# A change to a kernel

A Trainium2 kernel in raw Bass. Each change is traced through the code before it is run; then its result is given, and at the end why.

## The inputs

From the reference program:

~~~python
D_MODEL = 1024
BATCH = 1
SEQ = 1024
DEPTH = 1
CHUNK = 64
Q_BLOCK = 128
A_HEADS = 8
A_HEAD_DIM = 64
B_Q_HEADS = 16
B_KV_HEADS = 2
B_GROUP = B_Q_HEADS // B_KV_HEADS
B_HEAD_DIM = 64
WINDOW = 128
WINDOW_CHUNKS = WINDOW // CHUNK
NUM_BUCKETS = 32
MAX_DISTANCE = 128
TOTAL_HEADS = A_HEADS + B_Q_HEADS
D_FF = 4 * D_MODEL
DEEPNORM_ALPHA = (2 * DEPTH) ** 0.25
DEEPNORM_BETA = (8 * DEPTH) ** -0.25
LN_EPS = 1e-5
NEG_INF = -1e30
A_QK_WIDTH = A_HEADS * 2 * A_HEAD_DIM
A_V_WIDTH = A_HEADS * 2 * A_HEAD_DIM
B_Q_WIDTH = B_Q_HEADS * B_HEAD_DIM
B_KV_WIDTH = B_KV_HEADS * B_HEAD_DIM
IN_WIDTH = 2 * A_QK_WIDTH + A_V_WIDTH + B_Q_WIDTH + 2 * B_KV_WIDTH + 2 * D_MODEL
kernel_name = 'hybrid_diffattn_swa_sink_gated_deepnorm'
_drawn_inputs = setup_inputs
def setup_inputs(seed: int = 0) -> dict:
    key = jax.random.key(seed)
    ks = jax.random.split(key, 24)
    nrm = jax.random.normal
    f_in = D_MODEL ** -0.5
    col_scale = jnp.concatenate([
        jnp.ones((2 * A_QK_WIDTH,)), jnp.full((A_V_WIDTH,), DEEPNORM_BETA),
        jnp.ones((B_Q_WIDTH + B_KV_WIDTH,)), jnp.full((B_KV_WIDTH,), DEEPNORM_BETA),
        jnp.ones((2 * D_MODEL,))]) * f_in
    return {
        'x': nrm(ks[0], (BATCH, SEQ, D_MODEL)),
        'ln_in_g': 1.0 + 0.02 * nrm(ks[1], (D_MODEL,)),
        'ln_in_b': 0.02 * nrm(ks[2], (D_MODEL,)),
        'rel_bias': 0.5 * nrm(ks[3], (NUM_BUCKETS, TOTAL_HEADS)),
        'w_in': nrm(ks[4], (DEPTH, D_MODEL, IN_WIDTH)) * col_scale,
        'lambda_q1': 0.1 * nrm(ks[5], (DEPTH, A_HEAD_DIM)),
        'lambda_k1': 0.1 * nrm(ks[6], (DEPTH, A_HEAD_DIM)),
        'lambda_q2': 0.1 * nrm(ks[7], (DEPTH, A_HEAD_DIM)),
        'lambda_k2': 0.1 * nrm(ks[8], (DEPTH, A_HEAD_DIM)),
        'subln_g': 1.0 + 0.02 * nrm(ks[9], (DEPTH, 2 * A_HEAD_DIM)),
        'sinks': 0.5 * nrm(ks[10], (DEPTH, B_Q_HEADS)),
        'w_branch_a': nrm(ks[11], (DEPTH, A_V_WIDTH, D_MODEL)) * (DEEPNORM_BETA * A_V_WIDTH ** -0.5),
        'w_branch_b': nrm(ks[12], (DEPTH, B_Q_WIDTH, D_MODEL)) * (DEEPNORM_BETA * B_Q_WIDTH ** -0.5),
        'w_out': nrm(ks[13], (DEPTH, D_MODEL, D_MODEL)) * (DEEPNORM_BETA * f_in),
        'ln1_g': 1.0 + 0.02 * nrm(ks[14], (DEPTH, D_MODEL)),
        'ln1_b': 0.02 * nrm(ks[15], (DEPTH, D_MODEL)),
        'w_ff1': nrm(ks[16], (DEPTH, D_MODEL, D_FF)) * (DEEPNORM_BETA * f_in),
        'w_ff2': nrm(ks[17], (DEPTH, D_FF, D_MODEL)) * (DEEPNORM_BETA * D_FF ** -0.5),
        'ln2_g': 1.0 + 0.02 * nrm(ks[18], (DEPTH, D_MODEL)),
        'ln2_b': 0.02 * nrm(ks[19], (DEPTH, D_MODEL)),
    }
def setup_inputs(seed=0):
    import zlib
    import numpy as np
    out = dict(_drawn_inputs(seed))
    spreads = {}
    factors = {'lambda_q1': 200.0,
     'lambda_k1': 5.041,
     'lambda_q2': 7.362,
     'lambda_k2': 8.0,
     'subln_g': 26.971,
     'sinks': 200.0,
     'w_branch_b': 14.882,
     'ln1_g': 7.881,
     'ln1_b': 7.885,
     'ln2_g': 24.738,
     'ln2_b': 24.024}
    for name, (base, spread) in spreads.items():
        noise = np.random.default_rng([zlib.crc32(name.encode()), seed]).standard_normal(out[name].shape)
        drawn = base * np.exp(spread * noise) if base else spread * noise
        out[name] = __import__('jax').numpy.asarray(drawn.astype(out[name].dtype))
    for name, factor in factors.items():
        out[name] = (out[name] * factor).astype(out[name].dtype)
    return out
~~~

## The kernel

This version passes the check below. Parts that the changes do not touch are left out, as marked.

~~~python
import math
from contextlib import ExitStack
import numpy as np
import concourse.bass as bass
from concourse import mybir
F32 = mybir.dt.float32
F32R = mybir.dt.float32r
ALU = mybir.AluOpType
ACT = mybir.ActivationFunctionType
P = 128
SEQ = 1024
DM = 1024
KT = DM // P
NT = SEQ // P
HALF = 512
CHUNK = 64
# ... lines 17 to 19 left out
B_PAIRS = B_HEADS // 2
# ... lines 21 to 23 left out
ALPHA = 2.0 ** 0.25
# ... lines 25 to 27 left out
SCALE = HD ** -0.5
# ... lines 29 to 31 left out
TILES = ([(k, h) for h in range(A_HEADS) for k in ("qa", "ka", "va")]
         + [("kb", 0), ("vb", 0)] + [("qb", j) for j in range(B_PAIRS)]
         + [(kind, c) for kind in ("gb", "mb", "ga", "ma") for c in range(KT)]
         + [("ff", n) for n in range(2 * FF_STEPS)])
TILE = {t: n for n, t in enumerate(TILES)}
FF0 = TILE[("ff", 0)]
FREED_BY_ACT = ("va", "vb", "ga", "gb")
# ... lines 39 to 41 left out
B_STEPS = B_PAIRS // 2 * NT
FIRST = 3
ORDER = [(_n, _half) for _half in range(2) for _n in range(FIRST)]
for _n, (_kind, _i) in enumerate(TILES):
    if _n < FIRST:
        continue
    if _kind != "qb":
        ORDER += [(_n, 0), (_n, 1)]
    elif _i % 2 == 0:
        ORDER += [(_n, 0), (_n + 1, 0), (_n, 1), (_n + 1, 1)]
POS = {o: g for g, o in enumerate(ORDER)}
LAST = [max(POS[(_n, 0)], POS[(_n, 1)]) for _n in range(len(TILES))]
B_GROUP = POS[(TILE[("qb", 0)], 1)]
def freed(kind_by_act, group):
    return sum((TILES[ORDER[g][0]][0] in FREED_BY_ACT) == kind_by_act for g in range(group + 1))
def count_of(kinds, group):
    return sum(TILES[ORDER[g][0]][0] in kinds for g in range(group + 1))
MLP_FREED = freed(False, 2 * FF0 - 1)
BATCHES = []
for _h in range(A_HEADS):
    for _i in range(NT):
        if _i > 0:
            BATCHES += [("pa", _h, _i - 1, b) for b in range(1 + (_i - 1) // 4)]
        elif _h > 0:
            BATCHES += [("pa", _h - 1, NT - 1, b) for b in range(2)]
        if _i == 1:
            BATCHES += [("va", _h, b) for b in range(2)]
BATCHES += [("pa", A_HEADS - 1, NT - 1, b) for b in range(2)]
BATCHES += [("vb", 0, b) for b in range(2)]
BATCHES += [("pb", s, b) for s in range(B_STEPS) for b in range(2 if s % NT else 1)]
BATCHES += [(kind, t, b) for kind in ("ya", "h1") for t in range(NT) for b in range(2)]
BATCH = {b: n for n, b in enumerate(BATCHES)}
# ... lines 74 to 79 stand in the diff
FF_ORDER = [(0, 0), (0, 1), (1, 1), (1, 0)]
U_SLOT = [0, 2, 3, 5]
PRODUCTS, QUARTER = 7, 4
PER_STEP = PRODUCTS * QUARTER
RING0 = 2 * NT
# ... lines 85 to 87 left out
U_TAIL = {(n, half): b for b, (n, half) in zip((0, 1, 2, 3, 4, 5, 6, 11), [(n + t, half) for n in (0, 2) for t, half in FF_ORDER])}
W2_TAIL = [7, 12, 9, 14]
def program(nc, x, ln_in_g, ln_in_b, rel_bias, w_in, lambda_q1, lambda_k1, lambda_q2, lambda_k2, subln_g, sinks,
# ... lines 91 to 96 left out
    with ExitStack() as ctx:
# ... lines 98 to 113 left out
        ident = sb("ident", [P, P])
# ... lines 115 to 117 left out
        ROWS = (slice(0, HD), slice(HD, P))
# ... lines 119 to 121 left out
        w_third = [y[1][:, 4 + part, :].rearrange("p (t c) -> p t c", t=KT) for part in range(2)]
# ... lines 123 to 126 left out
        pT_b = [[t[:, slot, 0:768] for t in y] for slot in (3, 6)]
        q_b = [t[:, 0:2, :].rearrange("p h (j q) -> p h j q", j=2) for t in y]
        s_b = mix[:, 0:2, :].rearrange("p s k -> p (s k)")[:, 0:1568].rearrange("p (s c k) -> p s c k", s=2, c=4)
# ... lines 130 to 146 left out
        (u, w2), (u_full, w2_full) = (
            [[t[:, :, :].rearrange("p s k -> p (s k)")[:, at:at + PRODUCTS * HALF].rearrange("p (s q) -> p s q", s=PRODUCTS) for t in pair]
             for at in (0, PRODUCTS * HALF)] for pair in (y, y_full))
# ... lines 150 to 172 left out
        neg_mean = small[:, 248:252]
        sink_b, neg_sink = (small[:, 160 + 16 * n:176 + 16 * n].rearrange("p (g c) -> p g c", c=4) for n in range(2))
        mx4, neg_max4, sums4, inv4 = (small[:, 192 + 8 * n:200 + 8 * n].rearrange("p (s c) -> p s c", s=2) for n in range(4))
        sq_sum = small[:, 72:136].rearrange("p (t h) -> p t h", h=A_HEADS)
        std = small[:, 256:260]
# ... lines 178 to 183 stand in the diff
        table_loaded = sem("table_loaded")
        gb_loaded = sem("gb_loaded")
        gb_turned = sem("gb_turned")
        h_turned = sem("h_turned")
        h_hi = sem("h_hi")
# ... lines 189 to 208 left out
        tr_hi = sem("tr_hi")
        tr_lo = sem("tr_lo")
        scores_done = sem("scores_done")
        scores_read = sem("scores_read")
# ... lines 213 to 216 left out
        pb_scaled = sem("pb_scaled")
# ... lines 218 to 272 left out
        def w_tile(n, part):
            return w_third[part] if n == FIRST - 1 else w[part][:, n % 2]
# ... lines 275 to 279 left out
        def w_source(kind, n):
            cols = {"qa": Q_A, "ka": K_A, "va": V_A, "kb": K_B, "vb": V_B, "ga": G_A, "gb": G_B}
            if kind == "qb":
                src = w_in[0].rearrange("(t p) c -> p t c", p=P)
                return [(w_raw[:, :, g * HD:(g + 1) * HD],
                         src[:, :, Q_B + (n + 8 * g) * HD:Q_B + (n + 8 * g + 1) * HD]) for g in range(2)]
# ... lines 286 to 289 left out
            if kind in cols:
                src = w_in[0, :, cols[kind] + n * P:cols[kind] + (n + 1) * P]
            elif kind == "ma":
                src = w_branch_a[0, :, n * P:(n + 1) * P]
            else:
                src = w_ff1[0, :, n * P:(n + 1) * P]
            src = src.rearrange("(t p) c -> p t c", p=P)
            return [(w_raw[:, g * 4:g * 4 + 4, :], src[:, g * 4:g * 4 + 4, :]) for g in range(2)]
# ... lines 298 to 300 left out
        def probs_tiles(batch):
# ... lines 302 to 305 left out
            if kind == "pb":
# ... lines 307 to 309 left out
                return [(j, p_b[:, s % 2, HALF + j * P:HALF + (j + 1) * P]) for j in range(2)]
            if kind in ("ya", "h1"):
                _, t, b = batch
                return [(n, res[:, t, (4 * b + n) * P:(4 * b + n + 1) * P]) for n in range(4)]
            src = vT
# ... lines 315 to 321 stand in the diff
                return [(pT[i % 2][part][:, 4 * b:4 * b + c, :], bank[:, 0:c, :])]
# ... lines 323 to 329 stand in the diff
            if kind == "vb":
                tiles = slice(4 * batch[2], 4 * batch[2] + 4)
                return ([(v_main[part].rearrange("p t (g e) -> p t g e", e=HD)[:, tiles, 0:3:2, :], bank.rearrange("p t (g e) -> p t g e", g=2))]
                        + [(v_side[part][g * HD:(g + 1) * HD, tiles, g * HD:(g + 1) * HD], bank[CHUNK:P, :, g * HD:(g + 1) * HD]) for g in range(2)])
            _, t, b = batch
            dst = hT if kind == "h1" else y
            return [(dst[part][:, 4 * b:4 * b + 4, t * P:(t + 1) * P], bank[:, :, :])]
        @block.sync
        def _(sp):
            def load_weights(n):
                if n >= 1:
                    sp.wait_ge(w_lo_done, n)
                for dst, src in w_source(*TILES[n]):
                    sp.dma_start(dst, src).then_inc(raw_loaded, 16)
            def constants(signal, *pairs):
                for dst, src in pairs:
                    sp.dma_start(dst, src).then_inc(signal, 16)
# ... lines 347 to 349 left out
            for t in range(NT):
                sp.dma_start(res[:, t, :], x[0, t * P:(t + 1) * P, :]).then_inc(x_loaded[t], 16)
                if t == 1:
                    constants(gb_loaded, (ident[:, :], identity), (gb_rows[0:KT], by_tile(ln_in_g)), (gb_rows[KT:2 * KT], by_tile(ln_in_b)))
# ... lines 354 to 366 left out
            def skewed(head, first, n):
                return bass.AP(bias_rows.tensor, head * P * LINE + NEAR + first, [[LINE - 1, P], [1, n]])
            def load_bias_a(h):
                if h >= 2:
                    sp.wait_ge(scores_read, SCORE[("a", h - 1, 0, 0, 0)])
# ... lines 372 to 375 left out
            def load_bias_b(g):
# ... lines 377 to 380 left out
                if g >= 2:
                    sp.wait_ge(scores_read, SCORE[("b", g - 1, 0, 0, 0)])
# ... lines 383 to 385 left out
            for n in range(2, FF0):
# ... lines 387 to 422 left out
                if kind == "ma" and i == 0:
                    sp.wait_ge(scores_read, SCORE[("b", B_STEPS // NT - 1, NT - 1, 1, 0)] + 1)
# ... lines 425 to 444 left out
            def load_w2(s, row):
# ... lines 446 to 449 left out
                at = s * 2 + row
                src = ff2[:, bass.ds(at if isinstance(s, int) else sp.snap(at), 1), :]
                sp.dma_start(w2_full[:, 5 * row:5 * row + 2, :], src.rearrange("p n (h c) -> p (n h) c", h=2)).then_inc(w2_loaded[row], 16)
# ... lines 453 to 496 left out
        def _(pe):
            def three(bank, lhs, rhs, start, stop):
                pe.matmul(bank, lhs[0], rhs[0], start=start, stop=False)
                pe.matmul(bank, lhs[0], rhs[1], start=False, stop=False)
                return pe.matmul(bank, lhs[1], rhs[0], start=False, stop=stop)
            def group(n, half, kts=range(KT)):
                g = POS[(n, half)]
                if kts[0] == 0:
                    pe.wait_ge(w_lo_done, n + 1)
                    if g >= 2:
                        act = TILES[ORDER[g - 2][0]][0] in FREED_BY_ACT
                        pe.wait_ge(freed_act if act else freed_dve, freed(act, g - 2))
                right = y if TILES[n][0] in ("ma", "mb") else hT
                for t in kts:
                    mm = three(GEMM[g % 2][:, :], [w_tile(n, part)[:, t, :] for part in range(2)],
                               [a[:, t, half * HALF:(half + 1) * HALF] for a in right], t == 0, t == KT - 1)
                    if n == FF0 - 1 and half == 1 and t < KT - 1:
                        mm.then_inc(y_freed, 1)
                if kts[-1] == KT - 1:
                    mm.then_inc(gemm_done, 1)
# ... lines 517 to 534 stand in the diff
            pe.wait_ge(gb_loaded, 3 * 16)
            pe.transpose(PV[:, 0:2 * KT], gb_rows, ident[0:2 * KT, 0:2 * KT]).then_inc(gb_turned, 1)
            def turn_tokens(n):
                half, kt = n // KT, n % KT
                if n >= 4:
                    pe.wait_ge(h_full_done, n - 3)
                for t in range(4):
                    if kt == 0:
                        pe.wait_ge(ln_done, 4 * half + t + 1)
                    mm = pe.transpose(TURN[n % 4][:, t * P:(t + 1) * P], res[:, 4 * half + t, kt * P:(kt + 1) * P], ident[:, :])
                mm.then_inc(h_turned, 1)
# ... lines 546 to 548 left out
            pe.matmul(SC[0][0:A_HEADS + B_HEADS, 0:LINE], table, onehot, start=True, stop=True).then_inc(line_done, 1)
            for n in range(KT):
# ... lines 551 to 553 left out
                group(0, 0, [n])
            for kt in (0, 4):
                group(1, 0, range(kt, kt + 4))
                for n in range(2):
                    turn_tokens(KT + kt // 2 + n)
            for kt in range(0, KT, 2):
                group(2, 0, range(kt, kt + 2))
                turn_tokens(KT + 4 + kt // 2)
            for kt in range(KT):
                pe.wait_ge(*turned_lo(KT + kt))
                group(0, 1, [kt])
            for n in (1, 2):
                group(n, 1)
            pe.wait_ge(line_sb_done, 1)
            def attend_a(h, i):
                n = h * NT + i
                pe.wait_ge(tr_lo, max(BATCH[("pa", h, i, i // 4)], BATCH[("va", h, 1)]) + 1)
                if n:
                    pe.wait_ge(pv_read, n)
                for t in range(i + 1):
                    pe.matmul(PV[:, 0:2 * P], pT[i % 2][0][:, t, :], v_a[:, t, :, :], start=t == 0, stop=False)
                    mm = pe.matmul(PV[:, 0:P], pT[i % 2][1][:, t, :], v_a[:, t, 0, :], start=False, stop=t == i)
                mm.then_inc(pv_done, 1)
            for h in range(A_HEADS):
                at = 0
                for i in range(NT):
# ... lines 580 to 582 left out
                    def block_a(c, i=i):
                        keys = slice(c * HALF, min((c + 1) * HALF, (i + 1) * P))
                        for m in range(2):
                            unit = SCORE[("a", h, i, m, c)]
                            if unit >= 3:
                                pe.wait_ge(scores_read, unit - 2)
                            for part in range(2):
                                mm = pe.matmul(SC[unit % 3][:, 0:keys.stop - keys.start], q_a[h % 2][m][part][:, i * P:(i + 1) * P],
                                               k_a[h % 2][m][:, keys], start=part == 0, stop=part == 1)
                            mm.then_inc(scores_done, 1)
# ... lines 593 to 595 left out
                    for piece in range(HALVES[i]):
                        group(*ORDER[6 * (h + 1) + at // 2], range(at % 2 * 4, at % 2 * 4 + 4))
                        at += 1
                        if piece == 0:
# ... lines 600 to 605 left out
                                    pe.wait_ge(probs_ready, probs_count(step - 1) + b + 1)
                                    transposes(("pa", (step - 1) // NT, (step - 1) % NT, b))
                            if step >= 2:
                                attend_a((step - 2) // NT, (step - 2) % NT)
                            if i == 1:
# ... lines 611 to 618 stand in the diff
                if i % 4 == 0:
                    pe.wait_ge(freed_dve, freed(False, POS[(TILE[("qb", 2 * g + 1)], half)]))
# ... lines 621 to 629 stand in the diff
                pe.wait_ge(tr_lo, BATCH[("pb", s, 1 if i else 0)] + 1)
                if s == 0:
                    pe.wait_ge(v_zero, 2)
                    pe.wait_ge(pv_read, A_HEADS * NT)
                else:
                    pe.wait_ge(ob_read, s)
                values = [[t[:, i, 0:P] for t in v_main], [t[:, i, CHUNK:192] for t in v_main]]
                if i:
                    values.append([t[:, i - 1, :] for t in v_side])
                for n, v in enumerate(values):
# ... lines 640 to 647 stand in the diff
                    pe.wait_ge(probs_ready, probs_count(A_HEADS * NT))
                    for b in range(2):
                        transposes(("pa", A_HEADS - 1, NT - 1, b))
                    attend_a(A_HEADS - 1, NT - 2)
                    continue
                if s == 1:
                    group_b(1)
                    attend_a(A_HEADS - 1, NT - 1)
                    pe.wait_ge(freed_act, freed(True, LAST[TILE[("vb", 0)]]))
# ... lines 657 to 669 stand in the diff
                for c in range(KT):
                    if kind == "a":
                        pe.wait_ge(y_rows, c + 1)
                        for b in range(2):
                            transposes(("ya", c, b))
                    for half in range(2):
                        if kind == "a" or c >= 2:
                            group(TILE[("g" + kind, c)], half)
                if kind == "a":
                    pe.wait_ge(tr_lo, BATCH[("ya", NT - 1, 1)] + 1)
                else:
                    pe.wait_ge(yb_lo, KT)
                for c in range(KT):
                    for half in range(2):
                        group(TILE[("m" + kind, c)], half)
            for at, n in enumerate(WO_ORDER):
                pe.wait_ge(merged_lo, 2 * n + 2)
                pe.wait_ge(*wo_split(n))
                for g in range(4):
                    t, half = g // 2, g % 2
                    mm = three(RING[g][:, :], [a[:, n, t * P:(t + 1) * P] for a in hT],
                               [a[:, n, half * HALF:(half + 1) * HALF] for a in y], at == 0, at == KT - 1)
                    if at == KT - 1:
                        mm.then_inc(ring_done, 1)
# ... lines 694 to 698 left out
            for t in range(2, NT):
                for half in range(2):
                    pe.wait_ge(ring_read, ring - 3)
                    for n in range(KT):
                        mm = three(RING[ring % 4][:, :], [a[:, n, t * P:(t + 1) * P] for a in hT],
                                   [a[:, n, half * HALF:(half + 1) * HALF] for a in y], n == 0, n == KT - 1)
                    mm.then_inc(ring_done, 1)
# ... lines 706 to 709 left out
            def hidden(s, k, kts=range(KT)):
                n, half = FF_ORDER[k]
                if kts[0] == 0:
# ... lines 713 to 716 left out
                for t in kts:
                    mm = three(GEMM[k % 2][:, :], [a[:, n, t, :] for a in w],
                               [a[:, t, half * HALF:(half + 1) * HALF] for a in hT], t == 0, t == KT - 1)
                if kts[-1] == KT - 1:
                    mm.then_inc(gemm_done, 1)
# ... lines 722 to 732 left out
            def last_result():
                pe.wait_ge(w2_lo, FAST * PRODUCTS + 8)
                for g in range(2 * NT):
# ... lines 736 to 739 left out
                    for n in range(4):
                        mm = three(RING8[g % 6][:, :], [a[:, U_TAIL[n, t // 4], t % 4 * P:(t % 4 + 1) * P] for a in y_block],
                                   [a[:, W2_TAIL[n] + half, :] for a in y_block], n == 0, n == 3)
                    mm.then_inc(ring_done, 1)
            pe.wait_ge(tr_lo, BATCH[("h1", 3, 1)] + 1)
# ... lines 745 to 747 left out
            pe.wait_ge(tr_lo, BATCH[("h1", NT - 1, 1)] + 1)
            for piece in range(1, 4):
                hidden(0, piece)
            result(0)
            with pe.Fori(1, FAST) as s:
                for piece in range(4):
                    hidden(s, piece)
                result(s)
            for s in (FAST, FAST + 1):
                for piece in range(4):
                    hidden(s, piece)
            last_result()
        @block.scalar
        def _(act):
# ... lines 762 to 770 left out
            def batch_hi(batch, scale=1.0):
                act.wait_ge(tr_done, BATCH[batch] + 1)
                for dst, src in batch_views(batch, 0):
                    ins = act.activation(dst, src, ACT.Copy, scale=scale)
                ins.then_inc(tr_hi, 1)
            def group_hi(n, half):
# ... lines 777 to 780 left out
                src = GEMM[g % 2][:, :]
                if kind == "qa":
                    for m in range(2):
                        ins = act.activation(q_a[h % 2][m][0][ROWS[m], cols], src[ROWS[m]], ACT.Copy, scale=SCALE)
                    ins.then_inc(qk_hi, 1)
                elif kind == "ka":
                    for m in range(2):
                        ins = act.activation(k_a[h % 2][m][ROWS[m], cols], src[ROWS[m]], ACT.Copy)
                    ins.then_inc(qk_hi, 1)
                elif kind == "qb":
                    act.activation(q_b[0][:, half, h % 2, :], src, ACT.Copy, scale=SCALE).then_inc(qk_hi, 1)
                elif kind == "kb":
                    act.activation(k_b[0][:, cols], src, ACT.Copy).then_inc(qk_hi, 1)
                elif kind in ("va", "vb"):
                    act.activation(vT[:, cols], src, ACT.Copy).then_inc(freed_act, 1)
                else:
                    act.activation(res[:, h, cols], src, ACT.Sigmoid).then_inc(freed_act, 1)
            def double_queries(h):
                act.wait_ge(qk_hi, count_of(("qa", "ka", "kb", "qb"), POS[(TILE[("qa", h)], 1)]))
                for m in range(2):
                    hi = q_a[h % 2][m][0]
                    ins = act.activation(hi[ROWS[1 - m]], hi[ROWS[m]].bitcast(F32), ACT.Copy)
                ins.then_inc(q_doubled, 1)
# ... lines 804 to 828 left out
            for n in range(KT):
# ... lines 830 to 833 left out
                if n == 3:
                    act.wait_ge(line_done, 1)
                    act.activation(line_sb, SC[0][0:A_HEADS + B_HEADS, 0:LINE], ACT.Copy).then_inc(line_sb_done, 1)
# ... lines 837 to 878 left out
            for h in range(A_HEADS):
                at = 0
                for i in range(NT):
# ... lines 882 to 884 left out
                    for piece in range(HALVES[i]):
                        done = ORDER[6 * (h + 1) + at // 2] if at % 2 else None
                        if done and i != 1:
                            group_hi(*done)
                        at += 1
                        if piece == 0:
# ... lines 891 to 906 left out
            def yb_high(c, rows_read):
                act.wait_ge(scores_done, SCORE[("b", rows_read // NT, rows_read % NT, 1, 0)] + 1)
                act.wait_ge(ob_read, (c // 2 + 1) * NT)
                act.activation(y[0][:, c, :], res[:, c, :], ACT.Copy).then_inc(yb_hi, 1)
            def gate_raw(n, half):
                act.wait_ge(gemm_done, POS[(n, half)] + 1)
                act.activation(res[:, TILES[n][1], half * HALF:(half + 1) * HALF], GEMM[POS[(n, half)] % 2][:, :], ACT.Copy).then_inc(freed_act, 1)
            def o_rows_b(s):
# ... lines 915 to 925 stand in the diff
                    e = act.activation(s_b[:, slot, c, first:193], s_b[:, slot, c, first:193], ACT.Exp,
                                       bias=neg_max4[:, slot, c:c + 1], accum_out=sums4[:, slot, c:c + 1])
                e.then_inc(exp_done, 1)
                if s == 0:
# ... lines 930 to 935 stand in the diff
                    act.wait_ge(side_zero, 2)
                    for b in range(2):
                        batch_hi(("vb", 0, b))
                    out_rows(A_HEADS * NT - 1, A_HEADS - 1, NT - 1)
                    store_rows(A_HEADS * NT - 1)
# ... lines 941 to 949 stand in the diff
                if s == B_STEPS - 4:
# ... lines 951 to 957 stand in the diff
            o_rows_b(B_STEPS - 1)
            gate_raw(TILE[("gb", 1)], 1)
            def out_hi(n):
                act.wait_ge(wo_loaded[n], 16)
                if n < KT - 1:
# ... lines 963 to 966 left out
            for kind in ("b", "a"):
                for c in range(KT):
# ... lines 969 to 971 left out
                    elif c >= 2:
                        act.wait_ge(ob_read, B_STEPS)
# ... lines 974 to 979 left out
                    if kind == "a":
                        act.wait_ge(tr_lo, BATCH[("ya", c, 1)] + 1)
# ... lines 982 to 1046 left out
            def u_tail_high(piece):
                b = U_TAIL[piece // 4 * 2 + FF_ORDER[piece % 4][0], FF_ORDER[piece % 4][1]]
                hidden_cut(FAST, piece, y_block_full[1][:, b, :])
                act.wait_ge(freed_dve, MLP_FREED + 4 * FAST + piece + 1)
# ... lines 1051 to 1062 left out
            for piece in (5, 6, 7):
                u_tail_high(piece)
# ... lines 1065 to 1067 left out
        def _(pool):
            splits = [0]
            def split_weights(upto):
                while splits[0] <= min(upto, len(TILES) - 1):
                    n = splits[0]
                    pool.wait_ge(w_hi_done, n + 1)
                    for at in range(0, KT, 2):
                        ins = pool.tensor_tensor(w_tile(n, 1)[:, at:at + 2], w_raw[:, at:at + 2, :], w_tile(n, 0)[:, at:at + 2].bitcast(F32), ALU.subtract)
                    ins.then_inc(w_lo_done, 1)
# ... lines 1077 to 1087 left out
            for n in [*range(KT - 1), *range(KT, 2 * KT)]:
                kt, cols = n % KT, slice(n // KT * HALF, (n // KT + 1) * HALF)
                pool.wait_ge(h_hi, n + 1)
                for at in range(0, HALF, HALF // 2):
                    half_cols = slice(cols.start + at, cols.start + at + HALF // 2)
                    ins = pool.tensor_tensor(hT[1][:, kt, half_cols], h_full[:, n % 4, at:at + HALF // 2], hT[0][:, kt, half_cols].bitcast(F32), ALU.subtract)
                ins.then_inc(h_lo, 1)
# ... lines 1095 to 1098 left out
            for n in range(FIRST, TILE[("qb", 1)] + 1):
                if n == TILE[("vb", 0)]:
# ... lines 1101 to 1105 left out
            def set_sink(s):
                pool.tensor_copy(s_b[:, s % 2, :, 192:193], sink_b[:, s // NT, :].unsqueeze(2)).then_inc(sink_set, 1)
            pool.wait_ge(tr_done, BATCH[("pa", A_HEADS - 1, NT - 2, 1)] + 1)
            set_sink(0)
            set_sink(1)
            for s in range(B_STEPS):
                slot = s % 2
                pool.wait_ge(inv_ready, A_HEADS * NT + s + 1)
                if s == 0:
                    pool.wait_ge(tr_done, BATCH[("pa", A_HEADS - 1, NT - 1, 1)] + 1)
                if s >= 2:
                    pool.wait_ge(tr_done, BATCH[("pb", s - 2, 1 if (s - 2) % NT else 0)] + 1)
                if s % NT:
                    pool.tensor_tensor(p_b[:, slot, HALF:768].rearrange("p (c k) -> p c k", c=4), s_b[:, slot, :, 0:CHUNK],
                                       inv4[:, slot, :].unsqueeze(2).broadcast_to([P, 4, CHUNK]), ALU.mult)
                pool.tensor_tensor(p_b[:, slot, 0:HALF].rearrange("p (c k) -> p c k", c=4), s_b[:, slot, :, CHUNK:192],
                                   inv4[:, slot, :].unsqueeze(2).broadcast_to([P, 4, P]), ALU.mult).then_inc(pb_scaled, 1)
                if s == 0:
                    pool.wait_ge(pv_done, A_HEADS * NT)
                    for part in range(2):
                        pool.memset(v_main[part][:, :, HD:P].bitcast(F32), 0.0).then_inc(v_zero, 1)
                if s + 2 < B_STEPS:
# ... lines 1128 to 1132 left out
            for n in WO_POOL:
                pool.wait_ge(wo_hi, WO_ORDER.index(n) + 1)
                for at in range(0, DM, HALF):
                    ins = pool.tensor_tensor(y[1][:, n, at:at + HALF], mix[:, n % 4, at:at + HALF], y[0][:, n, at:at + HALF].bitcast(F32), ALU.subtract)
                ins.then_inc(wo_lo[0], 1)
            pool.wait_ge(ln_in_scaled, 2)
            for t in range(ROWS_DVE, NT):
                pool.wait_ge(res_loaded[t], 16)
                for at in range(0, DM, HALF):
                    ins = pool.tensor_tensor(res[:, t, at:at + HALF], res[:, t, at:at + HALF], ln_in[0][:, at:at + HALF], ALU.mult)
                ins.then_inc(h_gained[1], 1)
                pool.wait_ge(h_gained[1], t - ROWS_DVE + 1)
                for at in range(0, DM, HALF):
                    ins = pool.tensor_tensor(res[:, t, at:at + HALF], res[:, t, at:at + HALF], ln_in[1][:, at:at + HALF], ALU.add)
                ins.then_inc(h_rows[1], 1)
# ... lines 1148 to 1175 left out
            def u_tail_low(piece):
                tail_low(u_hi, piece, U_TAIL[piece // 4 * 2 + FF_ORDER[piece % 4][0], FF_ORDER[piece % 4][1]], u_lo)
# ... lines 1178 to 1188 left out
            for piece in (5, 6, 7):
                u_tail_low(piece)
        @block.vector
        def _(dve):
            ticks = [0]
            def link(ins):
                ticks[0] += 1
                ins.then_inc(dve_chain, 1)
                dve.wait_ge(dve_chain, ticks[0])
            def batch_lo(batch, scale=None):
                dve.wait_ge(tr_hi, BATCH[batch] + 1)
                for (dst, src), (hi, _) in zip(batch_views(batch, 1), batch_views(batch, 0)):
                    if scale is None:
                        ins = dve.tensor_tensor(dst, src, hi.bitcast(F32), ALU.subtract)
                    else:
                        ins = dve.scalar_tensor_tensor(dst, src, scale, hi.bitcast(F32), ALU.mult, ALU.subtract)
                ins.then_inc(tr_lo, 1)
            def qk_lo(n, half):
                kind, h = TILES[n]
                g = POS[(n, half)]
                dve.wait_ge(qk_hi, count_of(("qa", "ka", "kb", "qb"), g))
                cols = slice(half * HALF, (half + 1) * HALF)
                bank = GEMM[g % 2]
                if kind == "qb":
                    pieces = [[t[:, half, h % 2, :] for t in q_b] + [bank[:, :]]]
                elif kind == "kb":
                    pieces = [[t[:, cols] for t in k_b] + [bank[:, :]]]
                elif kind == "qa":
                    dve.wait_ge(q_zero, 2 * (h % 2 + 1))
                    pieces = [[t[ROWS[m], cols] for t in q_a[h % 2][m]] + [bank[ROWS[m], :]] for m in range(2)]
                else:
                    pieces = [[k_a[h % 2][m][rows, cols] for rows in (ROWS[m], ROWS[1 - m])] + [bank[ROWS[m], :]] for m in range(2)]
                for hi, lo, src in pieces:
                    ins = dve.scalar_tensor_tensor(lo, src, 1.0 if kind in ("ka", "kb") else SCALE, hi.bitcast(F32), ALU.mult, ALU.subtract)
                ins.then_inc(freed_dve, 1)
            def moments(n, t):
                s = n % 4
                for half in range(2):
                    ins = dve.bn_stats(stats[:, 6 * half:6 * half + 6], res[:, t, half * HALF:(half + 1) * HALF])
                link(ins)
# ... lines 1229 to 1249 left out
            def finish_row(n, t, src, shift):
# ... lines 1251 to 1254 left out
                dve.scalar_tensor_tensor(res[:, t, :], src, rstd[:, s:s + 1], shift, ALU.mult, ALU.add).then_inc(ln_done, 1)
            def row_and_sum(t, half, bank):
                cols = slice(half * HALF, (half + 1) * HALF)
                dve.tensor_tensor_reduce(out=res[:, t, cols], in0=res[:, t, cols], in1=bank, scale=1.0, scalar=0.0,
# ... lines 1259 to 1285 left out
            qk_lo(0, 0)
            for n in range(KT, 2 * KT):
# ... lines 1288 to 1290 left out
                if n == KT + 3:
                    qk_lo(1, 0)
            dve.wait_ge(const_loaded, 6 * 16)
            for m in range(2):
                ins = dve.tensor_tensor(lam_rows[:, 2 * m, :], lam_rows[:, 2 * m, :], lam_rows[:, 2 * m + 1, :], ALU.mult)
            link(ins)
            for m in range(2):
                ins = dve.reduce_sum(lam_e[:, m:m + 1], lam_rows[:, 2 * m, :], mybir.AxisListType.X)
            ins.then_inc(lam_dve, 1)
# ... lines 1300 to 1305 left out
            for n in range(2):
                qk_lo(n, 1)
# ... lines 1308 to 1327 left out
            for h in range(A_HEADS):
                at = 0
                dve.wait_ge(bias_ready, h + 1)
                link(dve.memset(bias_a[0:CHUNK, h % 2, SEQ - CHUNK:SEQ], MASKED))
                for i in range(NT):
# ... lines 1333 to 1335 left out
                    if step >= 2:
                        pi = (h, i - 2) if i >= 2 else (h - 1, NT + i - 2)
                        dve.wait_ge(tr_done, BATCH[("pa",) + pi + (pi[1] // 4,)] + 1)
                    for c in range(chunks):
                        for m in range(2):
                            lo, hi = c * HALF, min((c + 1) * HALF, (i + 1) * P)
                            n = SCORE[("a", h, i, m, c)]
                            dve.wait_ge(scores_done, n + 1)
                            off = (NT - 1 - i) * P
                            dve.tensor_tensor_reduce(out=s_a[:, slot, m, lo:hi], in0=SC[n % 3][:, 0:hi - lo],
                                                     in1=bias_a[:, h % 2, off + lo:off + hi], scale=1.0, scalar=MASKED,
                                                     op0=ALU.add, op1=ALU.max, accum_out=mx[:, slot, m, c:c + 1]).then_inc(scores_read, 1)
                        if c == 0 and i > 4:
                            combine(step - 1)
                        if c == 0 and late is not None:
                            qk_lo(*late)
                            late = None
                    dve.wait_ge(scores_read, SCORE[("a", h, i, 1, chunks - 1)] + 1)
# ... lines 1354 to 1358 left out
                    for piece in range(HALVES[i]):
                        if at % 2 and TILES[ORDER[6 * (h + 1) + at // 2][0]][0] not in FREED_BY_ACT:
                            if piece or i == 1:
                                late = ORDER[6 * (h + 1) + at // 2]
                            else:
                                qk_lo(*ORDER[6 * (h + 1) + at // 2])
                        at += 1
                        if piece:
# ... lines 1367 to 1371 left out
                            combine(step)
                        if step >= 2:
                            sum_halves(step - 2)
                        if i == 1:
                            for b in range(2):
# ... lines 1377 to 1384 stand in the diff
                dve.tensor_tensor(y[1][:, c, :], res[:, c, :], y[0][:, c, :].bitcast(F32), ALU.subtract).then_inc(yb_lo, 1)
            for s in range(B_STEPS):
                g, i, slot = s // NT, s % NT, s % 2
                first = 0 if i else CHUNK
                if i == 0:
                    dve.wait_ge(bias_b_loaded[g % 2], 64 * (g // 2 + 1))
                    dve.memset(bias_b[g % 2][0:CHUNK, :, :, 2 * CHUNK:192], MASKED)
                    link(dve.memset(bias_b[g % 2][CHUNK:P, :, :, 0:CHUNK], MASKED))
                if s >= 2:
                    dve.wait_ge(pb_scaled, s - 1)
                for m in range(2):
                    n = SCORE[("b", g, i, m, 0)]
# ... lines 1397 to 1403 stand in the diff
                dve.wait_ge(scores_read, SCORE[("b", g, i, 1, 0)] + 1)
                dve.scalar_tensor_tensor(neg_max4[:, slot, :], mx4[:, slot, :], -1.0, neg_sink[:, g, :], ALU.mult, ALU.min).then_inc(max_ready, 1)
                if s == 0:
                    dve.memset(v_side[1].bitcast(F32), 0.0).then_inc(side_zero, 1)
                    combine(A_HEADS * NT - 1)
# ... lines 1409 to 1428 stand in the diff
                dve.wait_ge(gemm_done, g + 1)
                dve.tensor_tensor(dst[:, c % 4 if dst is mix else c, cols], GEMM[g % 2][:, :], res[:, c, cols], ALU.mult).then_inc(freed_dve, 1)
            def merged_low(n):
                c, cols = n // 2, slice(n % 2 * HALF, (n % 2 + 1) * HALF)
                dve.wait_ge(merged_hi, n + 1)
                dve.tensor_tensor(hT[1][:, c, cols], res[:, c, cols], hT[0][:, c, cols].bitcast(F32), ALU.subtract).then_inc(merged_lo, 1)
            def over_norms(c):
                dve.wait_ge(o_loaded[c], 16)
                for h in range(A_HEADS):
                    z = res[:, c, h * P:(h + 1) * P]
                    ins = dve.tensor_scalar(z, z, sq_sum[:, c, h:h + 1], None, ALU.mult)
                ins.then_inc(y_rows, 1)
# ... lines 1441 to 1518 left out
            def dve_step(s):
# ... lines 1520 to 1543 left out
                for j in range(PER_STEP):
                    i, total = j // QUARTER, sums_of[j // QUARTER][j % QUARTER]
                    dve.wait_ge(ring_done, s * PER_STEP + (RING0 + j + 1))
                    bank = RING8[j % 8][:, :]
                    if not isinstance(s, int):
                        ins = dve.tensor_tensor(total, total, bank, ALU.add)
                    elif i in (0, 1, 4):
                        ins = dve.tensor_copy(total, bank)
                    else:
                        ins = dve.scalar_tensor_tensor(total, total, ALPHA, bank, ALU.mult, ALU.add)
                    ins.then_inc(ring_read, 1)
# ... lines 1555 to 1559 left out
            def tail_block(piece):
                hidden_block(FAST, piece, y_block_full[1][:, U_TAIL[piece // 4 * 2 + FF_ORDER[piece % 4][0], FF_ORDER[piece % 4][1]], :])
            p6, p7 = ([mix[:, at + n, :].rearrange("p (t c) -> p t c", t=2) for n in range(2)] for at in (0, 2))
            left, right, low_left, low_right = ([res[:, at + 2 * n:at + 2 * n + 2, cols] for n in range(2)]
                                                for at in (0, 4) for cols in (slice(0, HALF), slice(HALF, DM)))
# ... lines 1565 to 1568 left out
            for n in range(2):
                fold(left[n], first_sum[n]).then_inc(folded, 1)
# ... lines 1571 to 1588 left out
            for piece in (6, 7):
                tail_block(piece)
# ... lines 1591 to 1629 left out
~~~

## The check

Each version is built for the chip and then run in the instruction-level simulator with its race detector on. The run must end, and the outputs must be finite and agree with the reference within bounds. A version can fail by a data race, a semaphore race, a deadlock, NaN or inf, wrong values, a read of memory that it has not written, or a refusal by the build. The simulator fills memory that was never written with NaN and refuses most reads of bytes that still belong to an earlier tile. The race detector takes semaphore waits and drains, with what follows from them, as order. Queue order serves between TensorE's matmuls and transposes, except in the row-tile case below; on another engine it does not order a compute instruction's write after an earlier compute instruction's read, whatever the distance. It also counts as data races, when nothing orders them, two engines on one PSUM bank and 32-partition quadrant, reads included; two matmuls from different row tiles of one tiling mode into one bank and quadrant; and two Pool instructions in which different Q7 cores both read or both write the same 16 partitions, the cores being counted from each operand's start partition. A wait on an engine's compute instruction covers its earlier compute instructions. Most reads of SBUF or PSUM bytes last written under another tensor's name are refused, padding included.

## Change 1, to the kernel above

~~~diff
--- before.py
+++ after.py
@@ -74,6 +74,9 @@
 SCORES = [("a", h, i, m, c) for h in range(A_HEADS) for i in range(NT) for c in range(1 + i // 4) for m in range(2)]
 SCORES += [("b", s // NT, s % NT, m, 0) for s in range(B_STEPS) for m in range(2)]
 SCORE = {s: n for n, s in enumerate(SCORES)}
+PAIRED = SCORE[("b", 0, 2, 0, 0)]
+def tr_bank(n):
+    return 0 if BATCH[("pb", 0, 0)] <= n <= BATCH[("pb", B_STEPS - 1, 1)] else n % 2
 def probs_count(n):
     return sum(1 + m % NT // 4 for m in range(n))
 HALVES = [1, 1, 2, 2, 1, 2, 2, 1]
@@ -178,6 +181,9 @@
         banks = [ctx.enter_context(nc.psum_tensor(f"bank{i}", [P, HALF], F32)) for i in range(8)]
         GEMM, SC, TR, PV = banks[0:2], banks[2:5], banks[5:7], banks[7]
         TURN = TR + SC[1:3]
+        SC_PAIRED = SC + TR[1:2]
+        def score_bank(unit):
+            return SC_PAIRED[(unit - PAIRED) % 4] if unit >= PAIRED else SC[unit % 3]
         RING = [banks[2], banks[3], banks[4], banks[7]]
         RING8 = RING + [banks[5], banks[6], banks[0], banks[1]]
         ln_in_loaded = sem("ln_in_loaded")
@@ -315,7 +321,7 @@
             return [(n, src[:, (4 * batch[2] + n) * P:(4 * batch[2] + n + 1) * P]) for n in range(4)]
         def batch_views(batch, part):
             kind, n = batch[0], BATCH[batch]
-            bank = TR[n % 2][:, :].rearrange("p (n q) -> p n q", q=P)
+            bank = TR[tr_bank(n)][:, :].rearrange("p (n q) -> p n q", q=P)
             if kind == "pa":
                 _, h, i, b = batch
                 c = min(4, i + 1 - 4 * b)
@@ -323,7 +329,7 @@
             if kind == "pb":
                 _, s, b = batch
                 width = 512 if b == 0 else 256
-                return [(pT_b[s % 2][part][:, 512 * b:512 * b + width], TR[n % 2][:, 0:width])]
+                return [(pT_b[s % 2][part][:, 512 * b:512 * b + width], TR[tr_bank(n)][:, 0:width])]
             if kind == "va":
                 b = batch[2]
                 return [(v_a[:, 4 * b:4 * b + 4, part, :], bank[:, :, :])]
@@ -517,18 +523,17 @@
             def transposes(batch):
                 n = BATCH[batch]
                 if n >= 2:
-                    pe.wait_ge(tr_lo, n - 1)
+                    pe.wait_ge(tr_lo, n if tr_bank(n) == tr_bank(n - 1) else n - 1)
                 for at, src in probs_tiles(batch):
-                    mm = pe.transpose(TR[n % 2][:, at * P:(at + 1) * P], src, ident[:, :])
+                    mm = pe.transpose(TR[tr_bank(n)][:, at * P:(at + 1) * P], src, ident[:, :])
                 mm.then_inc(tr_done, 1)
             def scores(units, pieces):
-                if units[1] >= 3:
-                    pe.wait_ge(scores_read, units[1] - 2)
+                pe.wait_ge(scores_read, (units[0] - PAIRED) // 4 * 4 + PAIRED if units[0] >= PAIRED else units[1] - 2)
                 for queries, keys, at in pieces:
                     for left, right in ((0, 0), (0, 1), (1, 0)):
                         for m in range(2):
                             rows = slice(m * HD, (m + 1) * HD)
-                            mm = pe.matmul(SC[units[m] % 3][:, at:at + keys.stop - keys.start], queries[left][rows],
+                            mm = pe.matmul(score_bank(units[m])[:, at:at + keys.stop - keys.start], queries[left][rows],
                                            k_b[right][rows, keys], start=not (left or right), stop=left == 1)
                             if left == 1 and at == pieces[-1][2]:
                                 mm.then_inc(scores_done, 1)
@@ -611,8 +616,8 @@
                                 pe.wait_ge(freed_act, freed(True, LAST[TILE[("va", h)]]))
                                 for b in range(2):
                                     transposes(("va", h, b))
-            def group_b(piece):
-                group(*ORDER[B_GROUP + piece // 2], range(piece % 2 * 4, piece % 2 * 4 + 4))
+            def group_b(piece, kts=range(4)):
+                group(*ORDER[B_GROUP + piece // 2], range(piece % 2 * 4 + kts[0], piece % 2 * 4 + kts[-1] + 1))
             def scores_b(s):
                 g, i = s // NT, s % NT
                 half, at = i // 4, i % 4 * P
@@ -621,9 +626,10 @@
                 scores([SCORE[("b", g, i, m, 0)] for m in range(2)],
                        [([t[:, half, j, at:at + P] for t in q_b], slice(i * P - CHUNK if i else 0, (i + 1) * P), j * 192 + (0 if i else CHUNK))
                         for j in range(2)])
-            def transposes_b(s):
-                pe.wait_ge(pb_scaled, s + 1)
-                for b in range(2 if s % NT else 1):
+            def transposes_b(s, b):
+                if b == 0:
+                    pe.wait_ge(pb_scaled, s + 1)
+                if b == 0 or s % NT:
                     transposes(("pb", s, b))
             def attend_b(s):
                 i = s % NT
@@ -640,8 +646,13 @@
                     mm = three(PV[:, 0:2 * P], v, [t[:, n * 2 * P:(n + 1) * 2 * P] for t in pT_b[s % 2]], n == 0, n == len(values) - 1)
                 mm.then_inc(pv_done, 1)
             for s in range(B_STEPS):
-                if s != 1:
+                if s == 0:
+                    scores_b(0)
+                elif s % 2 == 0:
+                    if s == 2:
+                        pe.wait_ge(tr_lo, BATCH[("vb", 0, 1)] + 1)
                     scores_b(s)
+                    scores_b(s + 1)
                 if s == 0:
                     group_b(0)
                     scores_b(1)
@@ -657,13 +668,17 @@
                     for b in range(2):
                         transposes(("vb", 0, b))
                 if s < B_STEPS - 1:
-                    group_b(s + 1)
-                transposes_b(s - 1)
+                    group_b(s + 1, range(2))
+                transposes_b(s - 1, 0)
+                if s < B_STEPS - 1:
+                    group_b(s + 1, range(2, 4))
                 if s >= 2:
                     attend_b(s - 2)
+                transposes_b(s - 1, 1)
             group(TILE[("gb", 1)], 0)
-            transposes_b(B_STEPS - 1)
+            transposes_b(B_STEPS - 1, 0)
             attend_b(B_STEPS - 2)
+            transposes_b(B_STEPS - 1, 1)
             group(TILE[("gb", 1)], 1)
             attend_b(B_STEPS - 1)
             for kind in ("b", "a"):
@@ -915,11 +930,13 @@
                 g, i = s // NT, s % NT
                 act.wait_ge(pv_done, A_HEADS * NT + s + 1)
                 act.activation(res[:, 2 * g:2 * g + 2, i * P:(i + 1) * P], PV[:, 0:2 * P].rearrange("p (j q) -> p j q", j=2), ACT.Copy).then_inc(ob_read, 1)
-            def probs_hi(s):
-                for b in range(2 if s % NT else 1):
+            def probs_hi(s, b):
+                if b == 0 or s % NT:
                     batch_hi(("pb", s, b))
             for s in range(B_STEPS):
                 slot, first = s % 2, 0 if s % NT else CHUNK
+                if s % 2 and s > 1:
+                    probs_hi(s - 1, 0)
                 act.wait_ge(max_ready, A_HEADS * NT + s + 1)
                 act.wait_ge(sink_set, s + 1)
                 for c in range(4):
@@ -930,6 +947,8 @@
                     for b in range(2):
                         batch_hi(("pa", A_HEADS - 1, NT - 1, b))
                     out_rows(A_HEADS * NT - 2, A_HEADS - 1, NT - 2)
+                if s % 2 == 0 and s:
+                    probs_hi(s - 1, 0)
                 if s == 1 or s % 2 == 0 and 2 <= s < B_STEPS - 4:
                     group_hi(*ORDER[B_GROUP + s // 2])
                 if s == 1:
@@ -941,9 +960,10 @@
                 if s >= B_STEPS - 2:
                     act.wait_ge(yb_lo, 1)
                     gate_raw(TILE[("gb", 0)], s - (B_STEPS - 2))
-                if s >= 1:
-                    probs_hi(s - 1)
+                if s == 1:
+                    probs_hi(0, 0)
                 if s >= 2:
+                    probs_hi(s - 1, 1)
                     o_rows_b(s - 2)
                 if s % NT in (1, 3):
                     split_weights(TILE[("qb", 0)] + s // NT * 2 + s % NT // 2 + 2)
@@ -951,7 +971,8 @@
                     yb_high(0, B_STEPS - 5)
             yb_high(1, B_STEPS - 1)
             split_weights(TILE[("gb", 2)])
-            probs_hi(B_STEPS - 1)
+            for b in range(2):
+                probs_hi(B_STEPS - 1, b)
             o_rows_b(B_STEPS - 2)
             act.wait_ge(yb_lo, 2)
             gate_raw(TILE[("gb", 1)], 0)
@@ -1377,8 +1398,8 @@
                                 batch_lo(("va", h, b))
                             qk_lo(*late)
                             late = None
-            def probs_lo(s):
-                for b in range(2 if s % NT else 1):
+            def probs_lo(s, b):
+                if b == 0 or s % NT:
                     batch_lo(("pb", s, b))
             def yb_low(c):
                 dve.wait_ge(yb_hi, c + 1)
@@ -1397,7 +1418,7 @@
                     dve.wait_ge(scores_done, n + 1)
                     for j in range(2):
                         c = 2 * j + m
-                        ins = dve.tensor_tensor_reduce(out=s_b[:, slot, c, first:192], in0=SC[n % 3][:, j * 192 + first:(j + 1) * 192],
+                        ins = dve.tensor_tensor_reduce(out=s_b[:, slot, c, first:192], in0=score_bank(n)[:, j * 192 + first:(j + 1) * 192],
                                                        in1=bias_b[g % 2][:, j, m, first:], scale=1.0, scalar=MASKED,
                                                        op0=ALU.add, op1=ALU.max, accum_out=mx4[:, slot, c:c + 1])
                     ins.then_inc(scores_read, 1)
@@ -1409,20 +1430,29 @@
                     for b in range(2):
                         batch_lo(("pa", A_HEADS - 1, NT - 1, b))
                     sum_halves(A_HEADS * NT - 2)
-                if s == 1 or s % 2 == 0 and 2 <= s < B_STEPS - 4:
-                    qk_lo(*ORDER[B_GROUP + s // 2])
+                if s == 1:
+                    qk_lo(*ORDER[B_GROUP])
+                elif s % 2:
+                    probs_lo(s - 1, 0)
                 dve.wait_ge(exp_done, A_HEADS * NT + s + 1)
                 dve.reciprocal(inv4[:, slot, :], sums4[:, slot, :]).then_inc(inv_ready, 1)
+                if s % 2 == 0 and s:
+                    probs_lo(s - 1, 0)
+                    if s < B_STEPS - 4:
+                        qk_lo(*ORDER[B_GROUP + s // 2])
                 if s == 1:
                     sum_halves(A_HEADS * NT - 1)
                     for b in range(2):
                         batch_lo(("vb", 0, b))
-                if s >= 1:
-                    probs_lo(s - 1)
+                if s == 1:
+                    probs_lo(0, 0)
+                if s >= 2:
+                    probs_lo(s - 1, 1)
                 if s == B_STEPS - 3:
                     yb_low(0)
             yb_low(1)
-            probs_lo(B_STEPS - 1)
+            for b in range(2):
+                probs_lo(B_STEPS - 1, b)
             def gated(kind, c, half, dst):
                 g = POS[(TILE[(kind, c)], half)]
                 cols = slice(half * HALF, (half + 1) * HALF)
~~~

### Trace

1. Hunks in order.
- Module: adds `PAIRED` and `tr_bank(n)`.
- Banks: `SC_PAIRED = SC + TR[1:2]` is banks 2, 3, 4, 6, with `score_bank`.
- `batch_views`: the TR bank now comes from `tr_bank`.
- PE `transposes`: new bank and a new `tr_lo` threshold. `scores`: new `scores_read` threshold and bank.
- `group_b` takes `kts`; `transposes_b` is split by b.
- PE loop: scores for s and s+1 are issued at even s, with a `tr_lo` wait at s==2. Groups are split in two, and T(s-1,1) moves after `attend_b`. The tail changes likewise.
- ACT: `probs_hi(s, b)` is moved around the exps.
- DVE: `probs_lo(s, b)` and `qk_lo` are moved around the reciprocal, and scores are read from `score_bank(n)`.

2. Numbers. Each A head has 24 units, so A uses 0..191. B s=0 is 192,193; s=1 is 194,195; `PAIRED`=196. `B_STEPS`=32, so the last units are 254,255. Batches: 8×12 "pa" plus 16 "va" gives 112, "vb" is 112,113, "pb" is 114..173 (four times 15), "ya" starts at 174. ("pb",31,1) exists because 31%8=7.

3. Score banks. s=0 waits `units[1] - 2`=191: bank 2 last held 189 and bank 3 held 190, both read. s=1 waits 193: unit 194 follows 191 in bank 4, and 195 follows 192 in bank 2. s=2 (196,197 in banks 2,3) and s=3 (198,199 in banks 4,6) wait 196, so 195 and all before are read. s=4 and s=5 both wait 200, so 196..199 are read. At s=30 and 31 the wait is 252 = 196+56. No bank is rewritten before its read.

4. Do the two row tiles (rows 0:64 and 64:128) meet in one bank? From 196 on, index parity equals m, so m=0 stays in banks 2 and 4 and m=1 in 3 and 6. Unit 196 follows 195 (m=1) in bank 2, but the DVE read lies between. No row-tile conflict.

5. Bank 6 at its handovers. On entry, batch 113 has `tr_bank`=1, and PE waits `tr_lo` ≥ 114 before `scores_b(2)`. DVE's `batch_lo` waits for `tr_hi`, so ACT's read is covered too. From 114 on every "pb" uses bank 5. On exit, batch 175 goes to bank 6 and waits `tr_lo` ≥ 174, DVE's `probs_lo(31, 1)`, which follows DVE's read of unit 255. A wait on an engine's compute instruction covers its earlier compute instructions, so the handover is ordered.

6. Bank 5. Batch 114: `tr_bank(113)`=1, so the wait is 113, meaning 112 (bank 5) is done. Batch 115 waits 115, meaning 114 is done. Batch 174 has the same bank as 173 and waits 174. Each reuse follows both reads.

7. Split groups. Piece 4: `range(2)` gives kts 0..1, `range(2, 4)` gives 2..3; piece 5 gives 4..5 and 6..7. `kts[0] == 0` still holds once per group, and so does `kts[-1] == KT - 1`. The transposes between go to bank 5, so the GEMM accumulation bits are untouched.

8. Can the engines lock? First trips.
- PE s=0: scores 0, group_b(0), scores 1, pa, attend_a.
- PE s=1: group_b(1), attend_a, vb, half of group_b(2), T(0,0), the rest.
- PE s=2: the wait at 114 needs DVE s=1, whose `qk_lo` needs ACT's `group_hi` of pieces 0,1, already issued. It closes.
- Then scores 2,3; T(1,0) needs `pb_scaled` 2, from the DVE s=1 reciprocal. attend(0) needs `tr_lo` of (0,0), in DVE s=1. T(1,1) needs `tr_lo` of (1,0).
- DVE s=2: scores, max_ready, exp_done(2), reciprocal, `probs_lo(1, 0)`, `qk_lo`, `probs_lo(1, 1)`. ACT s=2: exp(2), `probs_hi(1, 0)`, `group_hi` of pieces 2,3 (finished by PE before attend), `probs_hi(1, 1)`, `o_rows_b(0)`. All orders agree.

9. Odd step, s=3. ACT starts with `probs_hi(2, 0)`, before exp(3). T(2,0) needs `pb_scaled` 3 (Pool s=2, from the DVE s=2 reciprocal) and `tr_lo` of (1,1), the end of DVE s=2. DVE issues max_ready(3) first, then `probs_lo(2, 0)`, then waits for exp_done(3). PE attend(1) needs `ob_read` 1, from ACT s=2; T(2,1) needs `probs_lo(2, 0)`, which is ahead of the exp wait. No circle.

10. Even step, s=4. `scores_read` 200 needs DVE's s=3 score reads. Those need `pb_scaled` 2, scores 3 (issued at PE s=2), and DVE s=2 complete, which needs T(1,1) from PE s=2. It closes. Pool s=4 needs `tr_done` of (2,1), from PE s=3. At s=8, `freed_dve` for (qb3,0) is ORDER[B_GROUP+3], done at DVE s=6; its pieces 6,7 ran at PE s=5,6. At s=9 only (8,0) exists, and every side uses the same `s % NT` test.

11. Group waits. Piece s+1 at odd s waits for group B_GROUP+(s-3)/2, freed at step s-3. Piece 30 at s=29 waits for +13, freed by `qk_lo` at s=26, the last even s below 28. That holds.

12. Do earlier writes hit live data? `q_b` half 0 for (qb2,0) is written at ACT s=4 after max_ready(4), so after scores 4 and therefore 3. Half 1 at s=8 follows scores 8. `pT_b[(s-1)%2]` is written after `tr_done` of T(s-1,0), and attend(s-3) precedes it on PE at step s-1; T(31,0) comes after attend(29). Pool's write of `p_b` waits for T(s-2,1). `neg_max4`, `sums4` and `inv4` at slot s%2 are guarded by exp_done, max_ready and `pb_scaled` as traced. No unordered reuse appears.

13. Tail. PE: group(gb1,0), T(31,0), attend(30), T(31,1), group(gb1,1), attend(31). attend(30) needs `ob_read` 30, from `o_rows_b(29)` at ACT s=31. group(gb1,0) needs gb0 half 0, from `gate_raw` at s=30. ACT's `yb_high(1, ...)` needs all scores, issued at s=30; DVE's `yb_low(1)` then precedes `probs_lo(31, 0)`. ACT `probs_hi(31, 1)` waits for T(31,1), which waits for `probs_lo(31, 0)`; that DVE instruction needs only the earlier `probs_hi(31, 0)`. It completes. `yb_high(0, 27)` at s=28 requires scores 27 done, the last use of half 0.

14. Operands. ACT and DVE read PSUM in fp32, one PSUM input each; the B scores' widths reach 384 of 512 columns. DVE and PE use the same `score_bank(n)`. Left-out lines between these hunks (pool 1128 to 1132, for instance) cannot be traced, but no printed count moves.

15. Weighing. Nothing printed fails. The riskiest access is the score write into bank 6, closed on entry by `pe.wait_ge(tr_lo, BATCH[("vb", 0, 1)] + 1)` and on exit by `tr_lo` ≥ 174. The forecast is that the version passes.

Verdict before the run: it passes the check (chance of passing: 91 in 100).

### Result

The version passed the check. It also gave the right result on a Trainium2 chip.

## Why change 1 passed

A near version failed with a data race:

~~~text
PsumBankConflict: PSUM bank conflict (core 0): PE WRITE(bank6) and the earlier DVE READ(bank6) both use PSUM bank 6, partitions 0-31, and nothing orders them: the earlier instruction is DVE instruction #1061 and engine PE is only synchronized with DVE instructions through #1060.
Prior Instruction I-13407 : DVE TensorTensor wait:S[tr_hi]>=114 out=[dt.float32r@y_lo_set+4864:[[8192, 128], [192, 4], [128, 2], [1, 64]]] in=[dt.float32@bank6_set:[[512, 128], [1, 512]], dt.float32@y_hi_set+4864:[[8192, 128], [192, 4], [128, 2], [1, 64]]] op=AluOpType.subtract 
[cut]
~~~

From that version to this one:

~~~diff
--- before.py
+++ after.py
@@ -650,4 +650,6 @@
                     scores_b(0)
                 elif s % 2 == 0:
+                    if s == 2:
+                        pe.wait_ge(tr_lo, BATCH[("vb", 0, 1)] + 1)
                     scores_b(s)
                     scores_b(s + 1)
~~~

The weakest place is the first paired score write into bank 6. `SC_PAIRED = SC + TR[1:2]` gives unit 199 (s=3) that bank, which last held batch 113, ("vb", 0, 1). The score guard for units 196 to 199 only asks for `scores_read` 196. DVE reaches that count at s=1 before its `batch_lo(("vb", 0, b))`. Batch 114 goes to bank 5, so its `transposes` only waits for `tr_lo` 113, which covers batch 112.

`pe.wait_ge(tr_lo, BATCH[("vb", 0, 1)] + 1)` supplies the missing order. It waits for 114, which is DVE's subtract for batch 113, itself issued after `tr_hi` 114, so ACT's read is covered too. The near version lacks exactly this wait. Its message names a DVE read of bank 6 with `S[tr_hi]>=114`, instruction #1061, while PE is synchronized only through #1060, which is likely batch 112's subtract. The exact PE instruction is not named; likely it is a score matmul for unit 199.

On exit, batch 175 waits for `tr_lo` 174, after DVE's last score read. The deciding rule, in the PSUM page and in the message, is that engines sharing a bank and quadrant need an order. The page describes a hardware error for simultaneous accesses. The near version on the chip: not run.

The trace in hindsight. The forecast was right. Step 5 decided it, by matching the `tr_lo` wait of 114 to the handover of bank 6; step 6 correctly gave batch 114 a wait of only 113, the gap in the near version. Step 11 is false at s=3: "freed at step s-3" would be step 0, but group B_GROUP+0 is freed by DVE at step 1, through `if s == 1: qk_lo(*ORDER[B_GROUP])`. Step 1 precedes step 3, so nothing breaks. The pass settles for the simulator the lock-order doubts of steps 8 to 10 and 13. Step 14 left Pool lines 1128 to 1132 open, and the run shows no fault from them.

To carry over. When a PSUM bank passes from one use to another, check that the new writer waits, directly or through a chain of waits, for an increment on the last read of the old use, or on a later compute instruction or drain of the engine that made that read; the new ring's counter may be satisfied before that read. Check the handover back as well.
